# A change to a kernel

A Trainium2 kernel in raw Bass. Each change is traced through the code before it is run; then its result is given, and at the end why.

## The inputs

From the reference program:

~~~python
D_MODEL = 1024
BATCH = 1
SEQ = 256
DEPTH = 2
N_MIXERS = 2
N_CONV_LAYERS = (DEPTH + 1) // 2
N_ATTN_LAYERS = DEPTH // 2
D_FF = 2816
CONV_WIDTH = 31
DIFF_HEAD_DIM = 64
N_DIFF_HEADS = D_MODEL // (2 * DIFF_HEAD_DIM)
Q_BLOCK = 128
EPS = 1e-6
kernel_name = "hybrid_conformer_conv_diff_attn_macaron"
_drawn_inputs = setup_inputs
def setup_inputs(seed: int = 0) -> dict:
    key = jax.random.key(seed)
    ks = jax.random.split(key, 24)
    D, F, W, H, d = D_MODEL, D_FF, CONV_WIDTH, N_DIFF_HEADS, DIFF_HEAD_DIM
    NC, NA = N_CONV_LAYERS, N_ATTN_LAYERS
    nrm = lambda k, shape, s: jax.random.normal(k, shape, jnp.float32) * s
    gain = lambda k, shape: 1.0 + nrm(k, shape, 0.02)
    return {
        "x": nrm(ks[0], (BATCH, SEQ, D), 1.0),
        "ffn_norm": gain(ks[1], (DEPTH, 2, D)),
        "ffn_w_in": nrm(ks[2], (DEPTH, 2, D, 2 * F), D ** -0.5),
        "ffn_w_out": nrm(ks[3], (DEPTH, 2, F, D), F ** -0.5),
        "mix_norm": gain(ks[4], (DEPTH, D)),
        "conv_w_in": nrm(ks[5], (NC, D, 2 * D), D ** -0.5),
        "conv_b_in": nrm(ks[6], (NC, 2 * D), 0.02),
        "conv_dw": nrm(ks[7], (NC, W, D), W ** -0.5),
        "conv_dw_b": nrm(ks[8], (NC, D), 0.02),
        "conv_ln_g": gain(ks[9], (NC, D)),
        "conv_ln_b": nrm(ks[10], (NC, D), 0.02),
        "conv_w_out": nrm(ks[11], (NC, D, D), D ** -0.5),
        "conv_b_out": nrm(ks[12], (NC, D), 0.02),
        "attn_w_qkv": nrm(ks[13], (NA, D, 3 * D), D ** -0.5),
        "attn_q_norm": gain(ks[14], (NA, d)),
        "attn_k_norm": gain(ks[15], (NA, d)),
        "attn_lq1": nrm(ks[16], (NA, d), 0.1),
        "attn_lk1": nrm(ks[17], (NA, d), 0.1),
        "attn_lq2": nrm(ks[18], (NA, d), 0.1),
        "attn_lk2": nrm(ks[19], (NA, d), 0.1),
        "attn_subln_g": gain(ks[20], (NA, 2 * d)),
        "attn_w_out": nrm(ks[21], (NA, D, D), D ** -0.5),
    }
def setup_inputs(seed=0):
    import zlib
    import numpy as np
    out = dict(_drawn_inputs(seed))
    spreads = {}
    factors = {'ffn_norm': 3.373,
     'mix_norm': 2.917,
     'conv_b_in': 3.73,
     'conv_ln_g': 3.484,
     'conv_ln_b': 3.742,
     'attn_q_norm': 7.459,
     'attn_k_norm': 7.827,
     'attn_subln_g': 6.488}
    for name, (base, spread) in spreads.items():
        noise = np.random.default_rng([zlib.crc32(name.encode()), seed]).standard_normal(out[name].shape)
        drawn = base * np.exp(spread * noise) if base else spread * noise
        out[name] = __import__('jax').numpy.asarray(drawn.astype(out[name].dtype))
    for name, factor in factors.items():
        out[name] = (out[name] * factor).astype(out[name].dtype)
    return out
~~~

## The kernel

This version passes the check below. Parts that the changes do not touch are left out, as marked.

~~~python
import math
from contextlib import ExitStack
import numpy as np
import concourse.bass as bass
from concourse import mybir
ALU = mybir.AluOpType
ACT = mybir.ActivationFunctionType
F32 = mybir.dt.float32
F32R = mybir.dt.float32r
AX_X = mybir.AxisListType.X
P = 128
D = 1024
T = 256
TT = T // P
KT = D // P
F = 2816
W = 31
# ... lines 18 to 23 left out
HUGE = 3e38
FAR = 1e36
CH = 256
FCH = F // CH
BANK = 512
UNIT = 2048
HALF = UNIT // 2
RAW = 3
RING = 6
AHEAD = 4
PIECED = 3
WARM = 10
XT_PIECES = [1, 2, 4, 8]
FIRST_CHUNKS = 3
# ... lines 38 to 44 stand in the diff
PC = 64
GROUPS = (D - VK * P) // PC
SHIFTS = 16
LAG = SHIFTS - 1
HALVES = 2 * GROUPS
HALF_COLS = SHIFTS * PC
DIAG_RING = 4
STAGES = [("ffn", 0, 0, FCH), ("conv", 0, 0, 2 * D // BANK), ("ffn", 0, 1, FCH),
          ("ffn", 1, 0, FCH), ("attn", 1, 0, 3 * D // BANK), ("ffn", 1, 1, FCH)]
SECOND = {"ffn": FCH, "conv": KT // 2, "attn": KT // 2}
UNIT0, CHUNK0, OUT0, FFN0 = [], [], [], []
_u = _c = _o = _f = 0
for _kind, _, _, _chunks in STAGES:
    UNIT0.append(_u)
# ... lines 59 to 68 left out
POWERS = [("turn", 0, 0), ("turn", 1, 0), ("ln", 0, 0), ("turn", 2, 0), ("turn", 3, 0), ("turn", 4, 0)] \
    + [("qk", m, t) for m in range(4) for t in range(TT)] \
    + [("out", g, t) for g in range(len(OUT_GROUPS)) for t in range(TT)] + [("turn", 5, 0)]
POWER_AT = {key: n for n, key in enumerate(POWERS)}
QKV_BLOCKS = [0, 4, 1, 5, 2, 6, 8, 9, 3, 7, 10, 11]
Q_AND_K = [0, 1, 2, 4]
VALUES = [3, 5]
PAIR = 2
GROUP = 4
TURNOVER = 14
SC_SLOTS = 3
AT_SLOTS = 8
STEPS = H * TT
AT_CHUNK = [7, 16, 24]
# ... lines 83 to 89 stand in the diff
    with ExitStack() as ctx:
        def sb(name, shape, dt=F32):
            return ctx.enter_context(nc.sbuf_tensor(name, shape, dt))
        def sem(name):
            return ctx.enter_context(nc.semaphore(name))
        raw = [sb(f"raw{i}", [P, UNIT]) for i in range(RAW)]
        w_hi = [sb(f"w_hi{i}", [P, UNIT], F32R) for i in range(RING)]
        w_lo = [sb(f"w_lo{i}", [P, UNIT], F32R) for i in range(RING)]
        xs = sb("xs", [P, TT, D])
        xg = sb("xg", [P, TT, D])
        gain = sb("gain", [P, 2, D])
        a_hi = sb("a_hi", [P, KT, T], F32R)
        a_lo = sb("a_lo", [P, KT, T], F32R)
        h_hi = sb("h_hi", [P, 2, 2, T], F32R)
# ... lines 104 to 106 left out
        ident = sb("ident", [P, P])[:, :]
# ... lines 108 to 139 left out
        mv = mix[:, at:at + 4].rearrange("p (t a) -> p t a", t=2)
        at += 4
        ln_v, ln_r, ln_b = mix[:, at:at + 2], mix[:, at + 2:at + 4], mix[:, at + 4:at + 6]
# ... lines 143 to 146 left out
        b_in = xg
# ... lines 148 to 195 left out
        gain_loaded = [sem("gain_loaded0"), sem("gain_loaded1")]
# ... lines 197 to 228 left out
        tap_done = sem("tap_done")
        product_done = sem("product_done")
        pair_summed = sem("pair_summed")
        c_turned = sem("c_turned")
        ln_b_set = sem("ln_b_set")
        ln_done = [sem(f"ln_done{j}") for j in range(KT // 2)]
        n_turned = sem("n_turned")
# ... lines 236 to 268 left out
        def by_parity(j):
            return (pg, pt)[j // 2][:, j % 2, :].rearrange("p (i n) -> p i n", i=2)
# ... lines 271 to 273 left out
        more_sum, pair_sum = places[0], places[1 + (MORE_PAIRS - 1) % 4]
        more = more_sum[:, 0:T]
        def pair_at(p):
            if p <= MORE_PAIRS + 3:
                return places[1 + (p - 1) % 4] if p else more_sum
            return pair_at(p - 3)
        def pair_free(p):
            if p < 5:
                return 0
            return p - 4 if p < MORE_PAIRS + 4 else p - 3
        def pair_delays(p):
            if p < MORE_PAIRS:
                return DVE_TILES - 1, range(2 * p, 2 * p + 2), 2 * p + 2
            q = p - MORE_PAIRS
            return DVE_TILES, range(2 * q, min(2 * q + 2, W)), MORE + min(2 * q + 2, W)
        def norm_turn(kt):
            if kt < 2:
                return acc[:, 2 + kt, 0:T]
            return (pg[:, 1, :], pt[:, 0, :], pt[:, 1, :])[kt // 2 - 1][:, kt % 2 * T:(kt % 2 + 1) * T]
        @block.sync
        def _(sp):
# ... lines 295 to 321 left out
            sp.dma_start(ident, shape_ident).then_inc(ident_loaded, 16)
# ... lines 323 to 338 left out
        def _(pool):
# ... lines 340 to 344 left out
            def rest_half(n, half):
                pool.wait_ge(hi_done, 2 * n + half + 1)
                cols = slice(half * HALF, (half + 1) * HALF)
                nc.gpsimd.tensor_tensor(w_lo[n % RING][:, cols], raw[n % RAW][:, cols],
                                        w_hi[n % RING][:, cols].bitcast(F32), ALU.subtract).then_inc(lo_done, 1)
            def rests(n):
                pool.wait_ge(lo_done, 2 * n)
                for half in range(2):
                    rest_half(n, half)
            def sum_pair(p):
                to = more_sum if p < MORE_PAIRS else pair_sum
                _, delays, products = pair_delays(p)
                n = len(delays) * T
                pool.wait_ge(product_done, products)
# ... lines 359 to 364 left out
            def set_bias(h):
                if h >= 2:
                    pool.wait_ge(mx_done, 2 * h - 2)
                nc.gpsimd.tensor_scalar(bias[:, h % 2, :], dist, -2.0 ** (-8.0 * (h + 1) / H), None, ALU.mult).then_inc(bias_set, 1)
# ... lines 369 to 372 left out
            for n, (kind, a, t) in enumerate(POWERS):
                src, dst = {"turn": lambda: (msq[:, a, :], rstd[:, a, :]), "ln": lambda: (ln_v, ln_r),
# ... lines 375 to 399 left out
                    pool.wait_ge(xg_ready, 4 * a)
                    load_gain(a + 2)
                if kind == "turn" and a == 0:
                    for h in range(DIAG_RING):
                        pool.wait_ge(hi_done, 2 * (12 + 2 * h))
                        load_diags(h)
                if kind == "turn" and a == CONV:
                    pool.dma_start(row, conv_row).then_inc(row_loaded, 16)
                    for w in range(*POOL_RESTS):
                        rests(UNIT0[CONV] + w)
                    for p in range(1, MORE_PAIRS):
                        sum_pair(p)
                    fold(more, more_sum, MORE_PAIRS - 1)
                    for p in range(MORE_PAIRS + 1, PAIRS):
                        sum_pair(p)
                    fold(cv[:, DVE_TILES, :], pair_sum, PAIRS - 1)
                    pool.wait_ge(pair_summed, PAIRS)
                    pool.wait_ge(tap_done, TAPS_DONE[1])
                    load_gain(a + 1)
                    load_gain(a + 2)
                if kind == "turn" and a == CONV + 1:
                    pool.wait_ge(x_ready, 4 * (CONV + 1))
                    with nc.allow_non_contiguous_dma(reason="per-feature vectors, once"):
                        for c in range(2):
                            for b, v in enumerate((attn_q_norm, attn_k_norm)):
                                pool.dma_start(gq[c * DH:(c + 1) * DH, b:b + 1],
                                               v[0].rearrange("(d a) -> d a", a=1)).then_inc(at_loaded, 16)
                        pool.dma_start(gs, attn_subln_g[0].rearrange("(d a) -> d a", a=1)).then_inc(at_loaded, 16)
                    for b, v in enumerate((attn_lq1, attn_lk1, attn_lq2, attn_lk2)):
                        pool.dma_start(lam4[:, b, :], v[0].partition_broadcast(P)).then_inc(at_loaded, 16)
        @block.tensor
        def _(pe):
            def unit_ready(n, i=0):
                pe.wait_ge(lo_done, 2 * (n + 1) + i * 2 * RING)
            def products(dst, stat_hi, stat_lo, moves, first, last, begins, ends=None, rests=None):
                for j, (m_hi, _) in enumerate(moves):
                    mm = pe.matmul(dst[j], stat_hi, m_hi, start=first, stop=False)
                    if begins and j == 0:
                        mm.then_inc(unit_begun, 1)
                for j, (_, m_lo) in enumerate(moves):
                    pe.matmul(dst[j], stat_hi, m_lo, start=False, stop=False)
                if rests is not None:
                    pe.wait_ge(s_lo_done, rests)
                for j, (m_hi, _) in enumerate(moves):
                    mm = pe.matmul(dst[j], stat_lo, m_hi, start=False, stop=last)
                    if ends is not None:
                        mm.then_inc(ends, 1)
            def first_unit(n, part, banks, hooks={}, i=0, norm=None):
# ... lines 448 to 451 left out
                if norm is not None:
                    pieces.sort(key=lambda piece: piece[1])
                for j, (k, t) in enumerate(pieces):
                    if j in hooks:
                        hooks[j]()
                    if norm is not None and k == 0:
                        pe.wait_ge(a_lo_done, 4 * norm + 2 * part + t + 1)
# ... lines 459 to 466 left out
                    products([banks[t]], a_hi[:, kt, tok], a_lo[:, kt, tok], [(hi[:, cols], lo[:, cols])],
# ... lines 468 to 489 left out
            def second_unit(s, n, left, first, last, hooks={}, i=0, by_tile=False, rests=None):
                unit_ready(n, i)
                hi, lo = w_hi[n % RING], w_lo[n % RING]
                def part(k, t, halves, end, begins):
# ... lines 494 to 497 left out
                    products([acc[:, 2 * t + h, :] for h in halves], s_hi[:, tok], s_lo[:, tok], moves,
# ... lines 499 to 515 left out
            def turn(r, half, t):
# ... lines 517 to 519 left out
                for k in range(4):
                    mm = pe.transpose(pt[:, t, k * P:(k + 1) * P], xg[:, t, half * BANK + k * P:half * BANK + (k + 1) * P], ident)
# ... lines 522 to 526 left out
            def enter(s, banks):
# ... lines 528 to 532 left out
                first_unit(UNIT0[s], 0, banks, {5: lambda: turn(s, 1, 0), 6: lambda: turn(s, 1, 1)}, norm=s)
                first_unit(UNIT0[s] + 1, 1, banks, norm=s)
            def ffn(s):
# ... lines 536 to 538 left out
                def turn_gated(c):
# ... lines 540 to 542 left out
                    for k in range(2):
                        for t in range(TT):
                            mm = pe.transpose(pt[:, 0, (2 * k + t) * P:(2 * k + t + 1) * P],
                                              hid[:, t, k * P:(k + 1) * P], ident)
# ... lines 547 to 571 left out
            def conv(s):
                u, c0 = UNIT0[s], CHUNK0[s]
                chunks = STAGES[s][3]
                def turn_u(c):
# ... lines 576 to 578 left out
                    for k in range(2):
                        for t in range(TT):
                            mm = pe.transpose(pt[:, c % 2, (2 * k + t) * P:(2 * k + t + 1) * P],
                                              hid[:, t, k * P:(k + 1) * P], ident)
                    mm.then_inc(u_turned, 1)
                for c in range(chunks):
                    banks = [(acc if c % 2 else pg)[:, t, :] for t in range(TT)]
                    if c >= 2:
                        pe.wait_ge(chunk_out, 2 * (c0 + c - 1))
                    if c == 0:
                        enter(s, banks)
                    else:
                        first_unit(u + 2 * c, 0, banks, {5: lambda: turn_u(c - 1)})
                        first_unit(u + 2 * c + 1, 1, banks)
                def sums(k):
                    return by_parity(k // 2)[:, :, k % 2 * P:(k % 2 + 1) * P]
                def biases(k0, k1):
                    pe.wait_ge(u_placed, k1)
                    pe.wait_ge(row_lo_done, 1)
                    at = sums(k0) if k1 == k0 + 1 else by_parity(k0 // 2)
                    ones = row_hi[:, (KT - VK) * P:(KT - VK) * P + P]
                    for part in (row_hi, row_lo):
                        b = part[:, (k0 - VK) * P:(k1 - VK) * P].rearrange("p (i n) -> p i n", i=1)
                        pe.matmul(at, ones, b.to_broadcast([1, 2, (k1 - k0) * P]), start=part is row_hi, stop=False)
                def taps(g, mid=None):
                    pe.wait_ge(u_placed, VK + g // 2 + 1)
                    for h in (2 * g, 2 * g + 1):
                        if h < DIAG_RING:
                            pe.wait_ge(diag_loaded[h], 16)
                        else:
# ... lines 609 to 615 stand in the diff
                        mm.then_inc(diag_used, 1)
                def turn_tile(k):
                    if k < DVE_TILES:
                        pe.wait_ge(tap_done, TAPS_DONE[k | 1])
                    else:
                        pe.wait_ge(pair_summed, PAIRS)
                    for i in range(2):
                        mm = pe.transpose(by_parity(k // 2)[:, i, k % 2 * P:(k % 2 + 1) * P],
                                          cv[:, k, :].rearrange("p (m i) -> p i m", i=2)[:, i, :], ident)
                    return mm
                pe.wait_ge(pad_zero, 2)
                biases(VK, VK + 1)
                taps(0)
                turn_u(chunks - 1)
                taps(1)
                biases(VK + 1, KT)
                for g in range(2, 5):
                    taps(g)
                turn_tile(0)
                turn_tile(1).then_inc(c_turned, 1)
                def last_turns():
                    turn_tile(2)
                    turn_tile(3).then_inc(c_turned, 1)
                    turn_tile(4).then_inc(c_turned, 1)
                taps(5, last_turns)
                def keep_warm(count):
                    spare = w_hi[(u + 2 * chunks) % RING]
                    for _ in range(count):
                        pe.matmul(acc[:, 1, :], spare[:, 0:P], spare[:, 0:BANK], start=True, stop=True)
                unit_ready(u + 2 * chunks)
                def norm_back(j):
                    pe.wait_ge(ln_done[j], 2)
                    for k in range(2):
                        for i in range(2):
# ... lines 650 to 656 stand in the diff
                for w in range(KT // 2 - 1):
                    hooks = {0: lambda w=w: pe.wait_ge(s_hi_done, 2 * w + 1),
                             1 if w == 0 else 2: lambda w=w: pe.wait_ge(s_hi_done, 2 * w + 2)}
                    if w == 0:
                        hooks[2] = lambda: pe.wait_ge(act_done, 2)
                        hooks[3] = lambda: norm_back(2)
                    if w == 1:
                        hooks[1] = lambda: norm_back(3)
                    second_unit(s, u + 2 * chunks + w, a_left(w), w == 0, False, hooks, by_tile=w == 0, rests=2 * w + 1)
                pe.wait_ge(s_lo_done, KT)
                second_unit(s, u + 2 * chunks + KT // 2 - 1, a_left(KT // 2 - 1), False, True)
            def attn(s):
                u = UNIT0[s]
                reads = ({}, {})
                def pt_free(bank):
# ... lines 672 to 674 left out
                def turn_q(m, t):
                    pe.wait_ge(qn_done, TT * m + t + 1)
                    pt_free(t)
                    for k in range(GROUP):
                        mm = pe.transpose(pt[:, t, k * P:(k + 1) * P],
                                          xg[:, 0, t * BANK + k * P:t * BANK + (k + 1) * P], ident)
# ... lines 681 to 695 left out
                def turn_p(n):
                    pe.wait_ge(pr_done, n + 1)
                    pt_free(0)
                    for b in range(n % TT + 1):
                        mm = pe.transpose(pt[:, 0, b * P:(b + 1) * P], sc[:, n % SC_SLOTS, 0, b * P:(b + 1) * P], ident)
# ... lines 701 to 712 left out
                def turn_o(g, t):
                    pe.wait_ge(on_done, TT * g + t + 1)
                    pt_free(t)
                    for k in range(OUT_GROUPS[g][1]):
                        mm = pe.transpose(pt[:, t, k * P:(k + 1) * P], out_heads(o_sb[:, t, :], g)[:, k * P:(k + 1) * P], ident)
# ... lines 718 to 762 left out
        def _(act):
# ... lines 764 to 770 left out
            def tick(n, i=0, mid=None):
                if n + AHEAD < UNITS:
                    round_half(n + AHEAD, 0, i)
                if mid is not None:
                    mid()
                if n + AHEAD < UNITS:
                    round_half(n + AHEAD, 1, i)
# ... lines 778 to 798 left out
            def ffn(s):
# ... lines 800 to 835 left out
                if s:
                    tick(u + 1)
                act.wait_ge(power_done, POWER_AT["turn", s, 0] + 1)
                gate(0)
                if s == 0:
                    tick(u)
                    hidden(0)
                    tick(u + 1)
                    gate(1)
                    tick(u + 2)
                    tick(u + 3, 0, lambda: hidden(1))
                    tick(u + 4)
                else:
                    tick(u + 2, 0, lambda: hidden(0))
                def chunk(c, i, skip_first):
                    n = u + 2 + 3 * (c - 1)
                    if not skip_first:
                        tick(n, i)
                    tick(n + 1, i)
                    gate(c, i)
                    tick(n + 2, i, lambda: hidden(c, i))
# ... lines 857 to 864 left out
                tick(u + 32)
            def conv(s):
                u, c0 = UNIT0[s], CHUNK0[s]
                chunks = STAGES[s][3]
                def place(c):
                    act.wait_ge(u_turned, c + 1)
                    for k in (2 * c, 2 * c + 1):
                        src = pt[:, c % 2, k % 2 * T:(k % 2 + 1) * T]
                        if k < VK:
                            mm = nc.scalar.copy(up[:, k, PAD:PAD + T], src)
                        else:
                            for half in range(2):
                                for i in range(2):
                                    mm = nc.scalar.copy(up2[i * PC:(i + 1) * PC, 2 * (k - VK) + half, LAG:LAG + P],
                                                        src[half * PC:(half + 1) * PC, :].rearrange("p (m i) -> p i m", i=2)[:, i, :])
                        mm.then_inc(u_placed, 1)
# ... lines 881 to 884 left out
                def round_row():
                    act.wait_ge(row_loaded, 16)
                    nc.scalar.copy(row_hi, row).then_inc(row_hi_done, 1)
                def products(p0, p1):
                    for p in range(p0, p1):
                        k, delays, _ = pair_delays(p)
                        if p in (0, MORE_PAIRS):
                            act.wait_ge(u_placed, k + 1)
                        if pair_free(p):
                            act.wait_ge(pair_summed, pair_free(p))
                        for j in delays:
                            dst, src, weight = pair_at(p)[:, j % 2 * T:(j % 2 + 1) * T], up[:, k, j:j + T], chan[:, k, j:j + 1]
                            if j == 0:
                                mm = nc.scalar.activation(dst, src, ACT.Identity, bias=chan[:, k, W:W + 1], scale=weight)
                            else:
                                mm = nc.scalar.activation(dst, src, ACT.Copy, scale=weight)
# ... lines 901 to 911 stand in the diff
                    if c < chunks - 1:
                        sigmoids(c)
                products(MORE_PAIRS + 2, MORE_PAIRS + 4)
                sigmoids(chunks - 1)
                products(MORE_PAIRS + 4, MORE_PAIRS + 7)
                place(chunks - 1)
                products(MORE_PAIRS + 7, MORE_PAIRS + 12)
                round_half(u + 2 * chunks + AHEAD, 0)
                products(MORE_PAIRS + 12, MORE_PAIRS + 15)
                round_half(u + 2 * chunks + AHEAD, 1)
                products(MORE_PAIRS + 15, PAIRS)
                nc.scalar.activation(warm, chan[:, 0, 0:1], ACT.Silu)
                act.wait_ge(power_done, POWER_AT["ln", 0, 0] + 1)
                act.wait_ge(ln_b_set, 1)
                for i in range(2):
                    nc.scalar.activation(xg[:, i, T:2 * T], by_parity(1)[:, i, :], ACT.Identity,
                                         bias=ln_b[:, i:i + 1], scale=ln_r[:, i:i + 1]).then_inc(ln_done[1], 1)
                def silu(kt):
                    if kt % 2 == 0:
                        act.wait_ge(n_turned, kt // 2 + 1)
                    for dst, done in ((a_hi, s_hi_done), (cv, act_done)):
                        nc.scalar.activation(dst[:, kt, :].rearrange("p (m i) -> p i m", i=2),
                                             norm_turn(kt).rearrange("p (i m) -> p i m", i=2),
                                             ACT.Silu, bias=chan[:, kt, W + 2:W + 3], scale=chan[:, kt, W + 1:W + 2]).then_inc(done, 1)
                for kt in range(KT):
                    silu(kt)
                for w in range(1, 4):
                    tick(u + 2 * chunks + w)
            def attn(s):
                u, c0 = UNIT0[s], CHUNK0[s]
                def take(c, t):
                    act.wait_ge(chunk_done, 2 * (c0 + c) + t + 1)
                    src = acc[:, 2 + t, :] if c % 2 else pg[:, t, :]
                    if c in VALUES:
                        nc.scalar.activation(vv[:, t, VALUES.index(c) * BANK:(VALUES.index(c) + 1) * BANK], src, ACT.Copy,
                                             scale=rstd[:, s, t:t + 1]).then_inc(qkv_out, 1)
                        return
# ... lines 949 to 951 left out
                    nc.scalar.activation(xg[:, 0, t * BANK:(t + 1) * BANK], src, ACT.Copy, scale=rstd[:, s, t:t + 1])
                    nc.scalar.activation(xg[:, 1, t * BANK:(t + 1) * BANK], src, ACT.Square,
# ... lines 954 to 983 left out
                def squares(g, t):
# ... lines 985 to 988 left out
                    nc.scalar.activation(out_heads(xg[:, 1, t * BANK:(t + 1) * BANK], g), out_heads(o_sb[:, t, :], g),
# ... lines 990 to 1004 left out
                tick(u + 2)
# ... lines 1006 to 1028 left out
                tick(u + 6)
# ... lines 1030 to 1111 left out
        def _(dve):
# ... lines 1113 to 1119 left out
            def rest_half(n, half, i=0):
                dve.wait_ge(hi_done, 2 * n + half + 1 + i * 2 * RING)
                cols = slice(half * HALF, (half + 1) * HALF)
                nc.vector.tensor_tensor(w_lo[n % RING][:, cols], raw[n % RAW][:, cols],
                                        w_hi[n % RING][:, cols].bitcast(F32), ALU.subtract).then_inc(lo_done, 1)
            def tick(n, i=0, mid=None):
                if n + AHEAD < UNITS:
                    rest_half(n + AHEAD, 0, i)
                if mid is not None:
                    mid()
                if n + AHEAD < UNITS:
                    rest_half(n + AHEAD, 1, i)
            def update(r, half, t, scale):
                cols = slice(half * BANK, (half + 1) * BANK)
                dve.wait_ge(acc_done, 4 * (r - 1) + 2 * half + t + 1)
                nc.vector.scalar_tensor_tensor(out=xs[:, t, cols], in0=acc[:, 2 * t + half, :], scalar=scale,
                                               in1=xs[:, t, cols], op0=ALU.mult, op1=ALU.add).then_inc(x_ready, 1)
            def times_gain(r, half, t):
# ... lines 1138 to 1140 left out
                nc.vector.tensor_tensor(xg[:, t, cols], xs[:, t, cols], gain[:, r % 2, cols], ALU.mult).then_inc(xg_ready, 1)
            def turn_rest(r, half, t):
                dve.wait_ge(a_hi_done, 4 * r + 2 * half + t + 1)
                dst = (slice(None), slice(4 * half, 4 * half + 4), slice(t * P, (t + 1) * P))
                nc.vector.tensor_tensor(a_lo[dst], pt[:, t, :].rearrange("p (k n) -> p k n", k=4),
                                        a_hi[dst].bitcast(F32), ALU.subtract).then_inc(a_lo_done, 1)
            def token_factors(r):
                dve.wait_ge(ss_done, 4 * (r + 1))
                link(nc.vector.tensor_tensor(msq[:, r, :], ss[:, r, :, 0], ss[:, r, :, 1], ALU.add))
                nc.vector.tensor_scalar(msq[:, r, :], msq[:, r, :], 1.0 / D, EPS, ALU.mult, ALU.add).then_inc(mean_done, 1)
            def enter(s, scale):
                if s == 0:
                    def tile(kt):
# ... lines 1154 to 1156 left out
                        nc.vector.scalar_tensor_tensor(out=a_lo[:, kt, :], in0=xT[:, kt, :], scalar=gain0[:, kt:kt + 1],
                                                       in1=a_hi[:, kt, :].bitcast(F32), op0=ALU.mult, op1=ALU.subtract)                             .then_inc(a_lo_done if kt % 2 else tile_lo_done, 1)
                    def quarter(n, k):
# ... lines 1160 to 1164 left out
                        nc.vector.tensor_tensor(w_lo[n][:, cols], raw[n][:, cols], w_hi[n][:, cols].bitcast(F32),
                                                ALU.subtract).then_inc(lo_done if k % 2 else even_lo_done, 1)
# ... lines 1167 to 1173 left out
                    rest_half(3, 0)
                    rest_half(3, 1)
# ... lines 1176 to 1185 left out
                if s in (CONV + 1, ATTN + 1):
                    rest_half(n - 1, 0)
                    rest_half(n - 1, 1)
                rest_half(n, 0)
# ... lines 1190 to 1192 left out
                rest_half(n, 1)
            def ffn(s):
                f, u, c0, o0 = FFN0[s], UNIT0[s], CHUNK0[s], OUT0[s]
                def gated(c, i=0):
                    for t in range(TT):
                        dve.wait_ge(silu_done, 2 * (FCH * f + c) + t + 1 + i * 4)
                        src = pg[:, t, CH:2 * CH] if c else acc[:, 2 * t, CH:2 * CH]
                        nc.vector.scalar_tensor_tensor(out=hid[:, t, :], in0=src,
                                                       scalar=rstd[:, s, t:t + 1], in1=sil[:, t, :],
                                                       op0=ALU.mult, op1=ALU.mult).then_inc(chunk_out, 1)
# ... lines 1203 to 1210 left out
                def hidden(c, i=0):
                    dve.wait_ge(h_hi_done, FCH * f + c + 1 + i * 2)
                    nc.vector.tensor_tensor(h_lo[:, c % 2, :, :].rearrange("p k n -> p (k n)"),
                                            pt[:, 0, :] if by_tensor(s, c) else hT.rearrange("p k n -> p (k n)"),
                                            h_hi[:, c % 2, :, :].rearrange("p k n -> p (k n)").bitcast(F32),
                                            ALU.subtract).then_inc(h_lo_done, 1)
                if s:
                    tick(u + 1)
# ... lines 1219 to 1222 left out
                if s == 0:
                    tick(u)
                    hidden(0)
                    tick(u + 1)
                    gated(1)
                    tick(u + 2)
                    tick(u + 3, 0, lambda: hidden(1))
                    tick(u + 4)
                else:
                    tick(u + 2, 0, lambda: hidden(0))
                def chunk(c, i, skip_first):
                    n = u + 2 + 3 * (c - 1)
                    if not skip_first:
                        tick(n, i)
                    tick(n + 1, i)
# ... lines 1238 to 1240 left out
                    tick(n + 2, i, lambda: hidden(c, i))
# ... lines 1242 to 1246 left out
                    chunk(4, i, False)
                chunk(FCH - 2, 0, False)
                chunk(FCH - 1, 0, False)
                tick(u + 32)
            def conv(s):
                u, c0 = UNIT0[s], CHUNK0[s]
                chunks = STAGES[s][3]
                def glu(c, j0, j1):
                    src = acc if c % 2 else pg
                    dve.wait_ge(bin_loaded[c * CH // BANK], 16)
                    for t in range(TT):
                        dve.wait_ge(chunk_done, 2 * (c0 + c) + t + 1)
                        nc.vector.scalar_tensor_tensor(
                            out=ab[:, t, :].rearrange("p (g n) -> p g n", g=2),
# ... lines 1261 to 1266 stand in the diff
                        nc.vector.tensor_tensor(hid[:, t, :], ab[:, t, 0:CH], gates(c, t), ALU.mult).then_inc(chunk_out, 1)
                def dve_sum(k, j):
                    return cv[:, k, :] if j == W - 1 else acc[:, 2 + k // 2, k % 2 * T:(k % 2 + 1) * T]
                def tap(k, j):
                    if k == DVE_TILES - 1 and j == MORE:
                        dve.wait_ge(u_placed, k + 1)
                        dve.wait_ge(pair_summed, MORE_PAIRS)
                        mm = nc.vector.scalar_tensor_tensor(out=dve_sum(k, j), in0=up[:, k, j:j + T], scalar=chan[:, k, j:j + 1],
                                                            in1=more, op0=ALU.mult, op1=ALU.add)
                    elif j == 0:
                        dve.wait_ge(u_placed, k + 1)
                        mm = nc.vector.tensor_scalar(dve_sum(k, 0), up[:, k, 0:T], chan[:, k, 0:1], chan[:, k, W:W + 1],
                                                     ALU.mult, ALU.add)
                    else:
                        dve.wait_ge(tap_done, tapped[k])
                        mm = nc.vector.scalar_tensor_tensor(out=dve_sum(k, j), in0=up[:, k, j:j + T], scalar=chan[:, k, j:j + 1],
                                                            in1=dve_sum(k, j - 1), op0=ALU.mult, op1=ALU.add)
                    mm.then_inc(tap_done, 1)
                    tapped[VK] += 1
                    tapped[k] = tapped[VK]
                def both(j0, j1):
                    for j in range(j0, j1):
                        tap(0, j)
                        tap(1, j)
                        if j >= LATE:
                            tap(2, j - LATE)
                        if j >= LATE + MORE:
                            tap(3, j - LATE)
                tapped = [0] * (VK + 1)
                dve.wait_ge(pad_zero, 2)
                dve.wait_ge(table_loaded, 16)
                power_ready("turn", s, 0)
                glu(0, 0, 0)
# ... lines 1300 to 1305 stand in the diff
                glu(2, 0, 0)
                both(AT_CHUNK[1], AT_CHUNK[2])
                glu(3, AT_CHUNK[2], AT_CHUNK[2] + 1)
                both(AT_CHUNK[2] + 1, W)
                for j in range(W - LATE, W):
                    tap(2, j)
                    tap(3, j)
                assert tapped[:DVE_TILES] == TAPS_DONE
                def stats(j):
                    for i in range(2):
                        mm = nc.vector.bn_stats(bn[:, i, j, :], by_parity(j)[:, i, :])
                    return mm
                for j, turned_of, count in ((0, c_turned, 1), (1, c_turned, 2), (2, c_turned, 3), (3, diag_used, HALVES)):
                    dve.wait_ge(turned_of, count)
                    mm = stats(j)
                link(mm)
                for i in range(2):
                    mm = nc.vector.bn_aggr(mv[:, i, :], bn[:, i, :, :])
                link(mm)
                nc.vector.tensor_scalar(ln_v, mv[:, :, 1], EPS, None, ALU.add).then_inc(mean_done, 1)
                power_ready("ln", 0, 0)
                nc.vector.scalar_tensor_tensor(out=ln_b, in0=mv[:, :, 0], scalar=-1.0, in1=ln_r,
                                               op0=ALU.mult, op1=ALU.mult).then_inc(ln_b_set, 1)
                def norm(j):
                    for i in range(2):
                        nc.vector.tensor_scalar(xg[:, i, j * T:(j + 1) * T], by_parity(j)[:, i, :], mv[:, i, 0:1],
                                                ln_r[:, i:i + 1], ALU.subtract, ALU.mult).then_inc(ln_done[j], 1)
                def rest(kt):
                    dve.wait_ge(s_hi_done, kt + 1)
                    dve.wait_ge(act_done, kt + 1)
                    nc.vector.tensor_tensor(a_lo[:, kt, :], cv[:, kt, :], a_hi[:, kt, :].bitcast(F32),
                                            ALU.subtract).then_inc(s_lo_done, 1)
                norm(0)
                norm(2)
                rest(0)
                rest(1)
                norm(3)
                for kt in range(2, KT):
                    rest(kt)
                    if kt == 2:
                        dve.wait_ge(lo_done, 2 * (u + POOL_RESTS[1]))
                    if kt < 6:
                        rest_half(u + 6 + AHEAD + (kt - 2) // 2, kt % 2)
                dve.wait_ge(b_out_loaded, 16)
                for t in range(TT):
                    mm = nc.vector.tensor_tensor(xs[:, t, :], xs[:, t, :], b_out, ALU.add)
                link(mm)
                for w in range(3):
                    tick(u + 2 * chunks + w)
            def attn(s):
                u = UNIT0[s]
                def lambdas():
                    dve.wait_ge(at_loaded, 16 * 9)
                    link(nc.vector.tensor_scalar(gq[:, 0:1], gq[:, 0:1], DH ** -0.5, None, ALU.mult))
                    for a in range(2):
                        link(nc.vector.tensor_tensor(lprod, lam4[:, 2 * a, :], lam4[:, 2 * a + 1, :], ALU.mult))
# ... lines 1362 to 1367 left out
                def halves(a):
                    return xg[:, a, :].rearrange("p (t n) -> p t n", t=TT)
                def norm(scaled, factors, n, done):
                    g = factors.shape[-1]
                    factors = factors.rearrange("p (g a) -> p g a", a=1).to_broadcast([P, g, n])
                    scaled = scaled.rearrange("p (g d) -> p g d", d=n)
                    nc.vector.tensor_tensor(scaled, scaled, factors, ALU.mult).then_inc(done, 1)
                def mean_squares(squared, g, n, under):
                    link(nc.vector.reduce_sum(g, squared.rearrange("p (g d) -> p g d", d=n), AX_X))
                    nc.vector.tensor_scalar(g, g, under / n, under * EPS, ALU.mult, ALU.add).then_inc(mean_done, 1)
# ... lines 1378 to 1380 left out
                def norm_qk(m, t):
                    power_ready("qk", m, t)
                    norm(halves(0)[:, t, :], grr[:, t, :], DH, qn_done)
# ... lines 1384 to 1386 left out
                def norm_out(g, t):
                    power_ready("out", g, t)
                    norm(out_heads(o_sb[:, t, :], g), out_factors(grro, g, t), P, on_done)
# ... lines 1390 to 1401 left out
                def combined(n):
# ... lines 1403 to 1407 left out
                    link(nc.vector.tensor_scalar(f, rs[:, n % 8, 1:2], sm[:, slot, 0:1], nlam, ALU.mult, ALU.mult))
                    nc.vector.scalar_tensor_tensor(out=sc[:, slot, 0, 0:keys], in0=sc[:, slot, 1, 0:keys],
                                                   scalar=f, in1=sc[:, slot, 0, 0:keys],
                                                   op0=ALU.mult, op1=ALU.add).then_inc(pr_done, 1)
                def rest_o(g, t):
# ... lines 1413 to 1415 left out
                    nc.vector.scalar_tensor_tensor(out=a_lo[dst], in0=pt[:, t, 0:count * P].rearrange("p (k n) -> p k n", k=count),
                                                   scalar=gs, in1=a_hi[dst].bitcast(F32), op0=ALU.mult,
                                                   op1=ALU.subtract).then_inc(o_lo_done, 1)
                lambdas()
                rest_half(u + 5, 0)
                mean_qk(0, 0)
                dve.wait_ge(lam_exp, 1)
                link(nc.vector.tensor_tensor(nlam, lsum[:, 1:2], lsum[:, 0:1], ALU.subtract))
# ... lines 1424 to 1426 left out
                rest_half(u + 5, 1)
                norm_qk(0, 1)
                tick(u + 2)
                tick(u + 3)
                biased(0)
                rest_half(u + 8, 0)
# ... lines 1433 to 1443 left out
                rest_half(u + 8, 1)
                rest_half(u + 9, 0)
# ... lines 1446 to 1452 left out
                rest_half(u + 9, 1)
                combined(5)
                biased(6)
                rest_half(u + 10, 0)
# ... lines 1457 to 1459 left out
                rest_half(u + 10, 1)
# ... lines 1461 to 1463 left out
                rest_half(u + 11, 0)
                combined(9)
                biased(10)
                rest_half(u + 11, 1)
                combined(10)
                biased(11)
                tick(u + 8)
                combined(11)
                rest_half(u + 13, 0)
# ... lines 1473 to 1479 left out
                rest_half(u + 13, 1)
# ... lines 1481 to 1483 left out
                rest_half(u + 14, 0)
# ... lines 1485 to 1488 left out
                rest_half(u + 14, 1)
# ... lines 1490 to 1492 left out
                tick(u + 11)
                rest_half(u + 16, 0)
# ... lines 1495 to 1497 left out
                rest_half(u + 16, 1)
                norm_out(1, 0)
                norm_out(1, 1)
                rest_half(u + 17, 0)
                rest_o(1, 0)
                mean_out(2, 0)
                rest_half(u + 17, 1)
# ... lines 1505 to 1509 left out
                rest_half(u + 18, 0)
                rest_o(2, 1)
                rest_half(u + 18, 1)
# ... lines 1513 to 1520 left out
def weight_units(ffn_w_in, ffn_w_out, conv_w_in, conv_w_out, attn_w_qkv, attn_w_out):
# ... lines 1522 to 1529 left out
    for s, (kind, layer, which, chunks) in enumerate(STAGES):
# ... lines 1531 to 1536 left out
        else:
            first = halves(conv_w_in[0]) if kind == "conv" else banks(attn_w_qkv[0])
            out[u:u + 2 * chunks] = first.reshape(-1, P, UNIT)
            out[u + 2 * chunks:u + 2 * chunks + KT // 2] = pairs(conv_w_out[0] if kind == "conv" else attn_w_out[0])
    return out
def conv_layouts(dw, dw_b, ln_g, ln_b):
# ... lines 1543 to 1545 left out
    taps = dw[::-1, VK * P:].reshape(W, GROUPS, PC)
    spread = np.zeros((GROUPS, 2, PC, 2 * SHIFTS, PC), np.float32)
    c = np.arange(PC)
    for q in range(W):
        spread[:, 0, c, q, c] = taps[q]
        spread[:, 1, c, q + 1, c] = taps[q]
# ... lines 1552 to 1581 left out
~~~

## The check

Each version is built for the chip and then run in the instruction-level simulator with its race detector on. The run must end, and the outputs must be finite and agree with the reference within bounds. A version can fail by a data race, a semaphore race, a deadlock, NaN or inf, wrong values, a read of memory that it has not written, or a refusal by the build. The simulator fills memory that was never written with NaN and refuses most reads of bytes that still belong to an earlier tile.

## Change 1, to the kernel above

~~~diff
--- before.py
+++ after.py
@@ -38,7 +38,7 @@
 MIX = 7552
 VK = 5
 DVE_TILES = 4
-MORE = 14
+MORE = 18
 MORE_PAIRS = MORE // 2
 PAIRS = MORE_PAIRS - (-W // 2)
 ROWS = W + 3
@@ -83,7 +83,7 @@
 LATE = 12
 DVE_TAPS = DVE_TILES * W - MORE
 TAPS_DONE = [DVE_TAPS - 2 * LATE - 3, DVE_TAPS - 2 * LATE - 2, DVE_TAPS - 1, DVE_TAPS]
-POOL_RESTS = (5, 10)
+POOL_RESTS = (6, 10)
 def trunk(nc, x, ffn_norm, mix_norm, conv_b_in, conv_b_out,
           attn_q_norm, attn_k_norm, attn_lq1, attn_lk1, attn_lq2, attn_lk2, attn_subln_g,
           shape_ident, x_turned, shape_dist, conv_table, conv_diags, conv_row, units, out):
@@ -609,7 +609,7 @@
                             pe.wait_ge(diag_loaded_again[h % DIAG_RING], 16 * (h // DIAG_RING))
                         for i in range(SHIFTS // 2):
                             b = h % 2 * (SHIFTS // 2) + i
-                            if mid and b == SHIFTS - 2:
+                            if mid and b == SHIFTS // 2:
                                 mid()
                             mm = pe.matmul(sums(VK + g // 2)[:, :, g % 2 * PC:(g % 2 + 1) * PC], up2[:, g, LAG - b:LAG - b + P],
                                            diags[:, h % DIAG_RING, i * P:(i + 1) * P], start=False, stop=b == SHIFTS - 1 and g in (1, GROUPS - 1))
@@ -650,7 +650,7 @@
                             mm = pe.transpose(norm_turn(2 * j + k)[:, i * P:(i + 1) * P],
                                               xg[:, i, (2 * j + k) * P:(2 * j + k + 1) * P], ident)
                     mm.then_inc(n_turned, 1)
-                keep_warm(16)
+                keep_warm(11)
                 norm_back(0)
                 norm_back(1)
                 keep_warm(1)
@@ -901,11 +901,17 @@
                             mm.then_inc(product_done, 1)
                 act.wait_ge(table_loaded, 16)
                 enter(s)
+                def between(c):
+                    if c == 1:
+                        round_row()
+                    if c == chunks - 1:
+                        products(5, 7)
+                    place(c - 1)
                 for c in range(chunks):
                     if c:
-                        tick(u + 2 * c, 0, lambda: (round_row() if c == 1 else None, place(c - 1)))
+                        tick(u + 2 * c, 0, lambda: between(c))
                     if c == chunks - 1:
-                        products(5, MORE_PAIRS + 2)
+                        products(7, MORE_PAIRS + 2)
                     tick(u + 2 * c + 1)
                     if c == chunks - 2:
                         products(0, 5)
@@ -1261,6 +1267,8 @@
                             in0=src[:, t, :].rearrange("p (g n) -> p g n", g=2),
                             scalar=rstd[:, s, t:t + 1], in1=b_in[:, :, c * CH:(c + 1) * CH],
                             op0=ALU.mult, op1=ALU.add).then_inc(ab_done, 1)
+                        if c == t == 0:
+                            rest_half(u + 5, 0)
                     both(j0, j1)
                     dve.wait_ge(sig_done, 2 * c + 2)
                     for t in range(TT):
@@ -1300,6 +1308,7 @@
                 dve.wait_ge(row_hi_done, 1)
                 nc.vector.tensor_tensor(row_lo, row[:, 0:(KT - VK) * P], row_hi[:, 0:(KT - VK) * P].bitcast(F32),
                                         ALU.subtract).then_inc(row_lo_done, 1)
+                rest_half(u + 5, 1)
                 both(0, AT_CHUNK[0])
                 glu(1, AT_CHUNK[0], AT_CHUNK[0] + 1)
                 both(AT_CHUNK[0] + 1, AT_CHUNK[1])
~~~

### Trace

1. Hunks in order.
 - `MORE` 14 to 18 gives MORE_PAIRS 9 (was 7). `-W // 2` is -16, so PAIRS is 25 (was 23). DVE_TAPS is 124 - 18 = 106 (was 110). TAPS_DONE is [79, 80, 105, 106] (was [83, 84, 109, 110]). The `places` rotation, `product_done`, `pair_summed` and `tap_done` targets shift.
 - `POOL_RESTS` (6, 10): unit u+5 leaves Pool.
 - `mid` in `taps` fires at b == 8 instead of 14.
 - `keep_warm` goes from 16 to 11.
 - ACT gains `between(c)`, which runs `products(5, 7)` inside tick(u+6); the later call becomes `products(7, 11)`.
 - DVE does the two halves of u+5: one inside `glu(0)`, one after `row_lo`.

2. Are the tap counts still right? `both` runs j = 0..30: taps 0 and 1 each trip, tap 2 from j = 12, tap 3 from `j >= LATE + MORE` = 30. First trip j = 0 gives counts 1 and 2. Through j = 29 the total is 60 + 18 = 78. Trip j = 30 issues tap(0,30) = 79, tap(1,30) = 80, tap(2,18) = 81, tap(3,18) = 82. The tail j = 19..30 adds 24, ending at 105 and 106. The assert on `tapped` holds. Tile 3's taps 18..30 are contiguous, and the pairs cover 0..17.

3. Does the pair rotation hold? pair_at(9) is places[1], and `pair_sum` is places[1 + 8 % 4] = places[1], so they agree. p = 10, 11, 12 take places[2], [3], [4]; p = 13 maps to 10. pair_free(9) = 5: place 1's previous user was pair 5. pair_free(13) = 10: the previous user was pair 10. Nothing but p = 0 writes places[0]. Product counts: pair 8 ends at 18, pair 9 at 20, pair 24 at 18 + 31 = 49, and ACT issues 49. `pool.wait_ge(pair_summed, PAIRS)` asks for 25; sums 1..8, a fold, sums 10..24 and a fold make 25 if each raises by one, as the thresholds assume. The bodies of `fold` and the increment lines are left out.

4. Does the earlier `products(5, 7)` deadlock? Pair 5 waits `pair_summed` >= 1. Pool reaches `sum_pair(1)` after rests u+6..u+9, whose last half needs u+9 rounded. ACT does that in tick(u+5), before this place. Pairs 0..4 were issued at c = 2 with no pair wait. Pair 9 needs `u_placed` 5, and place(2) runs in the same `between(3)`, ahead of `products(7, 11)`. glu(2), which place(2) depends on through `turn_u(2)`, needs only sigmoids(2), already issued. No cycle shows.

5. Is u+5 ordered on `lo_done`? DVE's first half waits `hi_done` 2(u+5)+1, from ACT tick(u+1), which precedes sigmoids(0). The second half follows `row_hi_done`, raised in tick(u+2) at c = 1. Tick(u+2) begins with round_half(u+6, 0), whose raw slot is that of u+3, so it does not need u+5. Pool's `pool.wait_ge(lo_done, 2 * n)` with n = u+6 needs both DVE halves, so its increments come after them. DVE's later wait of 2(u+10) is met after Pool's u+9. The PE first needs u+5 at c = 2. Operands are SBUF, the same form as `rest_half` elsewhere. The enter lines doing u+4 are partly left out.

6. Does the earlier `mid` disturb an open accumulation? taps(5) adds into sums(7), the second half of by_parity(3), which is pt bank 1. The hook's transposes go to by_parity(1), pg bank 1, and by_parity(2), pt bank 0. The Trainium skill's PSUM page says a `first_mm` clears bits over only its own 2 KiB bank and quadrants, so group 5 keeps its bits. Tile 5's sums in pt bank 0 ended with g = 1's `stop` and are not added to afterwards. The hook's waits, TAPS_DONE[3] and PAIRS, depend on DVE, ACT and Pool work that does not await group 5. With b == 8 the hook still fires once, at h = 11.

7. keep_warm writes acc bank 1 with start and stop and nobody reads it; eleven against sixteen changes only time.

8. Which waits relied on the position of tap(3, MORE)? The read is `in1=more`, that is places[0][:, 0:T], by DVE. Afterwards Pool does:
 `pool.wait_ge(pair_summed, PAIRS)`
 `pool.wait_ge(tap_done, TAPS_DONE[1])`
 `load_gain(a + 1)`, `load_gain(a + 2)`.
 Both halves of `gain` are refilled only here, so gain is borrowed during conv. The pair wait covers the places that Pool sums. What does the tap wait cover? Taps read `up`, `chan`, earlier sums in acc, and `more`; they write acc and cv. TAPS_DONE[1] leaves tiles 2 and 3 still tapping `up` and `chan` for 24 counts or more, so it cannot guard those as a whole. The one operand it fits is `more`, whose reader was early.

9. Numbers for that. With MORE = 14, tap(3,14) came at j = 26. Through j = 25 there were 52 + 14 = 66 taps, so at j = 26 it was number 70, below TAPS_DONE[1] = 84: the wait covered the read. With MORE = 18 the read is number 82 and the wait asks for 80. The wait can pass after tap(1,30), with tap(2,18) and tap(3,18) still to run.

10. Does anything else order read 82 before the load? `pair_summed` 25 depends on ACT products and Pool sums; no product or sum waits on `tap_done` in the printed lines. DVE waits `pair_summed` >= 9 before tap 82, which orders the fold before the read, not the read before the load. The increments of tap 81 and 82 are not required. So the gain DMA and the read of `more` are unordered if places[0] lies in gain. The definition of `places` and the body of `load_gain` are left out; gain holds 2048 columns, four places of 512, out of five used.

11. Could the schedule hide it? Pool's 25 pair steps may finish after tap 82, in which case values would stay right. That would be timing only; no semaphore carries it, and a race detector looks for the missing order.

12. Weighing. Counts, rotation, rests, bank use and blocking waits close. The remaining fault is the stale guard: `pool.wait_ge(tap_done, TAPS_DONE[1])` asks for 80 while the last read of `more` is tap 82. The forecast is a data race between the gain load and tap(3,18). The doubt is that the location of `more` is inferred from the wait's purpose, the definition being left out.

Verdict before the run: it fails with a data race (chance of passing: 25 in 100).

### Result

The version failed with a data race.

~~~text
RaceCondition: Single-core race (core 0)
WRITE(gain) without proper synchronization with prior op READ(gain) which is DVE instruction #353, but this WRITE is only synchronized with DVE instructions through #351. The current op is SDMA packets on SWDGE queue 0 (qPoolDynamic) engines 0,1,2,3,4,5,6,7,8,9,10,11,12,13,14,15 (#11 on engine 0).
Prior Instruction I-6128 : DVE TensorScalarPtr wait:S[pair_summed]>=9 out=[dt.float32@acc_set+1792:[[2048, 128], [1, 256]]] in=[dt.float32@mix_set+1900:[[7552, 128], [1, 256]], dt.float32@mix_set+5480:[[7552, 128], [1, 1]], dt.float32@gain_set:[[2048, 128], [1, 256]]] op0=AluOpType.mult reverse0=False op1=AluOpType.add reverse1=False apply_transpose=False is_tensor_scalar_addr=False is_scalar_tensor_tensor=True is_tensor_tensor_scan=False negate_second_output=False  update:S[tap_done]++1
Current Instruction I-534 :  PL DMACopy wait:S[tap_done]>=80 out=[dt.float32@gain_set:[[2048, 128], [1, 1024]]] in=[dt.float32@in_ffn_norm_set+1024:[[0, 128], [1, 1024]]] queue=qPoolDynamic mode=Copy oob_is_err=True cce_op=AluOpType.bypass single_packet=False ant_dge_precooked=False  update:S[gain_loaded0]+=16
~~~

## Trying a fix

Steps 9 and 10 found it: the message's DVE #353, waiting `pair_summed` >= 9 and reading `gain`, is tap 82, tap(3,18); the Pool DMA waits `tap_done` >= 80, covering only #351. The wait must count that reader: 3 * MORE + 2 * LATE + 4 = 82.

~~~diff
--- before.py
+++ after.py
@@ -415,5 +415,5 @@
                     fold(cv[:, DVE_TILES, :], pair_sum, PAIRS - 1)
                     pool.wait_ge(pair_summed, PAIRS)
-                    pool.wait_ge(tap_done, TAPS_DONE[1])
+                    pool.wait_ge(tap_done, 3 * MORE + 2 * LATE + 4)
                     load_gain(a + 1)
                     load_gain(a + 2)
~~~

At 82 the wait includes the increment of tap(3,18), so both gain loads follow the last read of `more`; `pair_summed` 25 still covers the other places. Taps 81 and 82 need no refilled gain, so no cycle arises, and later increments are ordered after the counted ones on DVE. The remaining risk is a second fault that the race hid, in the later norms or the left-out lines; it seems small. Chance of passing: 88 in 100.

The patched version passed the check.

The run confirms that waiting for tap(3,18) removes the race and that the race hid no second fault that the check finds; the patched version was not run on a chip. It cures the fault and adds no surplus order: 82 is that tap's own count. It gives up no part of the change, only the overlap of the reload with taps 81 and 82. The formula holds while `LATE + MORE` is at most 30; beyond that, tap(3, MORE) falls in the tail.

## Why change 1 failed

A refill of a borrowed buffer has to be ordered after its last reader; here the `tap_done` wait gives that order only if its count includes that reader's increment. Before the change, `TAPS_DONE[1]` did so only because tap(3, MORE) came 14 taps earlier than that count.

A chip could be harmed: the Trainium skill's architecture page calls unsynchronised concurrent access to one memory a real hazard. Wrong values would appear only if the DMA writes bytes of `more` before tap(3,18) reads them.

The trace in hindsight. The forecast before the first run was right; steps 9 and 10 decided it.

False words: step 3, "Nothing but p = 0 writes places[0]". `sum_pair` has `to = more_sum if p < MORE_PAIRS`, so Pool's sums target it too. Step 8, "refilled only here": `load_gain(a + 2)` also stands after `pool.wait_ge(xg_ready, 4 * a)`. Step 4, that glu(2) "needs only sigmoids(2)": `glu` also waits on `bin_loaded` and `chunk_done`. None of these touches the cause.

Step 10 placed `more` in `gain` by inference, since the definition of `places` is left out; the message settles that. Step 3's total of 25 assumes that `fold` raises `pair_summed`, whose line is left out. Step 5 left part of `enter` open; the patched version's pass shows no fault there under the check.

To carry over. When a change moves the last read of a borrowed buffer, recount that read's place in the semaphore's sequence against the threshold guarding the buffer's refill, because a wait expressed through another event's count need not follow it.
